# A change to a kernel

A Trainium2 kernel in Tile. Each change is traced through the code before it is run; then its result is given, and at the end why.

## The inputs

From the reference program:

~~~python
D_MODEL = 1024
BATCH = 1
SEQ = 512
DEPTH = 2
N_MIXERS = 2
D_PLE = 256
D_FF = 2816
RMS_EPS = 1e-6
SSD_EXPAND = 2
SSD_D_INNER = SSD_EXPAND * D_MODEL
SSD_HEAD_DIM = 64
SSD_HEADS = SSD_D_INNER // SSD_HEAD_DIM
SSD_GROUPS = 8
SSD_D_STATE = 128
SSD_CONV = 5
SSD_CHUNK = 128
SSD_BC = SSD_GROUPS * SSD_D_STATE
SSD_CONV_DIM = SSD_D_INNER + 4 * SSD_BC
SSD_IN_DIM = SSD_D_INNER + SSD_CONV_DIM + 2 * SSD_HEADS
GRID_W = 64
NA_HEAD_DIM = 64
NA_HEADS = D_MODEL // NA_HEAD_DIM
NA_WIN_ROWS = 8
NA_WIN_COLS = 16
NA_QBLOCK_COLS = 16
NA_KBLOCK_COLS = NA_QBLOCK_COLS + NA_WIN_COLS
NA_RPB_ROWS = 2 * NA_WIN_ROWS - 1
NA_RPB_COLS = 2 * NA_WIN_COLS - 1
N_SSD_LAYERS = (DEPTH + 1) // 2
N_NA_LAYERS = DEPTH // 2
kernel_name = "bidir_hybrid_ssd_natten_macaron"
~~~

The reference program's inputs, by name, type and shape:

~~~text
x: float32 [1, 512, 1024]
p: float32 [2, 1, 512, 256]
ffn1_norm: float32 [2, 1024]
ffn1_w_gu: float32 [2, 1024, 5632]
ffn1_w_down: float32 [2, 2816, 1024]
mix_norm: float32 [2, 1024]
ffn2_norm: float32 [2, 1024]
ffn2_w_gu: float32 [2, 1024, 5632]
ffn2_w_down: float32 [2, 2816, 1024]
ple_norm: float32 [2, 1024]
ple_w_gate: float32 [2, 1024, 1024]
ple_w_proj: float32 [2, 256, 1024]
ple_post_norm: float32 [2, 1024]
ssd_w_in: float32 [1, 1024, 8256]
ssd_conv_w: float32 [1, 5, 6144]
ssd_conv_b: float32 [1, 6144]
ssd_dt_bias: float32 [1, 2, 32]
ssd_a_log: float32 [1, 2, 32]
ssd_d: float32 [1, 32]
ssd_norm: float32 [1, 2048]
ssd_w_out: float32 [1, 2048, 1024]
na_w_qkv: float32 [1, 1024, 3072]
na_q_norm: float32 [1, 64]
na_k_norm: float32 [1, 64]
na_rpb: float32 [1, 16, 15, 31]
na_w_out: float32 [1, 1024, 1024]
~~~

## The kernel

This version passes the check below. Parts that the changes do not touch are left out, as marked.

~~~python
from contextlib import ExitStack
import concourse.bass as bass
import concourse.tile as tile
from concourse import mybir
from concourse._compat import with_exitstack
F32 = mybir.dt.float32
F32R = mybir.dt.float32r
I32 = mybir.dt.int32
AF = mybir.ActivationFunctionType
ALU = mybir.AluOpType
AX = mybir.AxisListType
P = 128
T = 512
D = 1024
KD = D // P
DEPTH = 2
FF = 2816
NF = FF // P
CHUNKS = ((0, 8), (8, 15), (15, 22))
EPS = 1e-6
NH = 32
NG = 8
NC = T // P
NEG = -1.0e30
SCRATCH = 1024
FILL = 12288 - 10016
C_G1, C_GM, C_G2, C_GP, C_GQ = 0, 16, 32, 48, 64
C_SN = 80
C_D = 96
C_CW = 112
C_CB = 352
C_DTB, C_NQ, C_NK = 400, 401, 402
C_N = 403
M_LE, M_GE, M_GT, M_LT, M_ID, M_BLK, M_SEL = 0, 128, 256, 384, 512, 640, 768
M_N = 896
KC0 = (0, 8, 24, 32)
VAR = (0, 1, 1, 2)
@with_exitstack
def trunk(ctx, tc, A, out):
    nc = tc.nc
    v, s, g, te, sy = nc.vector, nc.scalar, nc.gpsimd, nc.tensor, nc.sync
    cp = ctx.enter_context(tc.tile_pool(name="cp", bufs=1))
    sp = ctx.enter_context(tc.tile_pool(name="sp", bufs=12))
    fp = ctx.enter_context(tc.tile_pool(name="fp", bufs=1))
    v.memset(fp.tile([P, FILL // 4], F32, name="fill")[:, :1], 0.0)
    wp = ctx.enter_context(tc.tile_pool(name="wp", bufs=4))
    bp = ctx.enter_context(tc.tile_pool(name="bp", bufs=1))
    ps = ctx.enter_context(tc.tile_pool(name="ps", bufs=2, space=bass.MemoryType.PSUM))
    dp = ctx.enter_context(tc.tile_pool(name="dp", bufs=1, space=bass.MemoryType.DRAM))
    uid = [0]
    def nm(t):
        uid[0] += 1
        return f"{t}{uid[0]}"
    def sm(shape, dt=F32):
        return sp.tile([P] + list(shape), dt, name=nm("sm"), tag="sm", bufs=12)
    def slot(tag, bufs):
        return lambda: bp.tile([P, T], F32, name=nm(tag), tag=tag, bufs=bufs)
    hs, t2, sc, sq = slot("hs", 8), slot("t2", 7), slot("sc", 15), slot("sq", 4)
    def md(dt=F32):
        return bp.tile([P, 2, T], dt, name=nm("md"), tag="md", bufs=24)
    def xa(dt=F32R):
        return md(dt)
    def rt():
        return bp.tile([P, T], F32, name=nm("rt"), tag="rt", bufs=3)
    def bank(tag, bufs):
        return ps.tile([P, T], F32, name=nm("ps"), tag=tag, bufs=bufs)
    mm_bank = lambda: bank("mm", 5)
    px_bank = lambda: bank("px", 3)
    cst = cp.tile([P, C_N], F32, name="cst")
    h = [hs() for _ in range(KD)]
    msk = cp.tile([P, M_N], F32, name="msk")
    ones_d = cp.tile([P, P], F32, name="ones_d")
    v.memset(ones_d, 1.0 / D)
    warm = cp.tile([P, 1], F32, name="warm")
    ident = msk[:, M_ID:M_ID + P]
    def col(i):
        return cst[:, i:i + 1]
    def park(k):
        hd = dp.tile([P, T], F32, name=nm("hd"))
        sy.dma_start(out=hd, in_=h[k])
        h[k] = None
        return hd
    def fetch(k, hd):
        h[k] = hs()
        sy.dma_start(out=h[k], in_=hd)
    stop = A.get("stage", 4 * DEPTH)
    def plan():
        for i in range(stop):
            l, w = divmod(i, 4)
            if w in (0, 2):
                gu, dn = (A["w_gu1"][l], A["w_dn1"][l]) if w == 0 else (A["w_gu2"][l], A["w_dn2"][l])
                for c, (a, b) in enumerate(CHUNKS):
                    for f in range(a, b):
                        yield gu[f, 0]
                        yield gu[f, 1]
                    for a, b in CHUNKS[max(c - 1, 0):c] + CHUNKS[-1:] * (c == len(CHUNKS) - 1):
                        if w == 2 and b == NF:
                            for n in range(2):
                                yield A["w_proj"][l, n]
                        for d in range(KD):
                            yield dn[d, :, a * P:b * P]
            elif w == 3:
                for n in range(KD):
                    yield A["w_gate"][l, n]
            elif l % 2 == 0:
                for n in range(65):
                    yield A["w_in"][n]
                for x in range(2):
                    for d in range(KD):
                        yield A["w_out"][d, :, x * 1024:(x + 1) * 1024]
            else:
                for n in range(24):
                    yield A["w_qkv"][n]
                for d in range(KD):
                    yield A["w_ao"][d]
    todo, raws, ready = plan(), [], []
    def load_unit():
        src = next(todo, None)
        if src is not None:
            raw = wp.tile([P, 1024], F32, name=nm("wr"), tag="wr", bufs=4)
            n = src.shape[-1]
            sy.dma_start(out=raw[:, :n], in_=src)
            raws.append((raw, n))
    def split_unit():
        load_unit()
        if raws:
            raw, n = raws.pop(0)
            hi = wp.tile([P, 1024], F32R, name=nm("wh"), tag="wh", bufs=3)
            s.copy(out=hi[:, :n], in_=raw[:, :n])
            lo = wp.tile([P, 1024], F32R, name=nm("wl"), tag="wl", bufs=3)
            v.tensor_sub(out=lo[:, :n], in0=raw[:, :n], in1=hi[:, :n])
            ready.append((hi, lo))
    def unit():
        while len(ready) < 3 and (raws or not ready):
            split_unit()
        return ready.pop(0)
    def gemm(pt, w, pairs, first=True, last=True, off=0, cols=slice(0, T)):
        hi, lo = w
        n = len(pairs)
        for k, xp in enumerate(pairs):
            sl = slice((off + k) * P, (off + k + 1) * P)
            te.matmul(out=pt, lhsT=hi[:, sl], rhs=xp[:, 0, cols], start=first and k == 0, stop=False)
            te.matmul(out=pt, lhsT=hi[:, sl], rhs=xp[:, 1, cols], start=False, stop=False)
            te.matmul(out=pt, lhsT=lo[:, sl], rhs=xp[:, 0, cols], start=False, stop=last and k == n - 1)
    def split(dst, src, gain):
        if gain is None:
            cast = s.copy(out=dst[:, 0, :], in_=src)
            v.tensor_sub(out=dst[:, 1, :], in0=src, in1=dst[:, 0, :])
        else:
            cast = s.activation(out=dst[:, 0, :], in_=src, func=AF.Copy, scale=gain)
            v.scalar_tensor_tensor(out=dst[:, 1, :], in0=src, scalar=gain, in1=dst[:, 0, :],
                                   op0=ALU.mult, op1=ALU.subtract)
        return cast
    def newton_rsqrt(m, y, a):
        v.tensor_scalar(out=y.bitcast(I32), in0=m.bitcast(I32), scalar1=1, scalar2=None, op0=ALU.arith_shift_right)
        v.tensor_scalar(out=y.bitcast(I32), in0=y.bitcast(I32), scalar1=-1, scalar2=0x5F3759DF,
                        op0=ALU.mult, op1=ALU.add)
        for _ in range(3):
            v.tensor_mul(out=a, in0=y, in1=y)
            v.scalar_tensor_tensor(out=a, in0=a, scalar=-0.5, in1=m, op0=ALU.mult, op1=ALU.mult)
            v.scalar_tensor_tensor(out=y, in0=a, scalar=1.5, in1=y, op0=ALU.add, op1=ALU.mult)
    class SumSq:
        def __init__(self):
            self.acc = None
        def add(self, src, fast=False):
            q = sq()
            s.activation(out=q, in_=src, func=AF.Square)
            if self.acc is None:
                self.acc = q
            else:
                (v if fast else g).tensor_add(out=self.acc, in0=self.acc, in1=q)
        def rsqrt(self, scale=1.0, eps=EPS):
            pt = px_bank()
            te.matmul(out=pt, lhsT=ones_d, rhs=self.acc, start=True, stop=True)
            m, a, y = sc(), sc(), rt()
            v.tensor_scalar(out=m, in0=pt, scalar1=scale, scalar2=eps, op0=ALU.mult, op1=ALU.add)
            newton_rsqrt(m, y, a)
            return y
        def begin(self, scale=1.0, eps=EPS):
            pt = px_bank()
            for c in range(NC):
                te.matmul(out=pt[:, c:c + 1], lhsT=self.acc[:, c * P:(c + 1) * P], rhs=ones_d[:, :1],
                          start=True, stop=True)
            m, a, self.y = sm([NC]), sm([NC]), sm([NC])
            v.tensor_scalar(out=m, in0=pt[:, :NC], scalar1=scale, scalar2=eps, op0=ALU.mult, op1=ALU.add)
            newton_rsqrt(m, self.y, a)
        def end(self):
            pt = px_bank()
            for c in range(NC):
                te.matmul(out=pt[:, c * P:(c + 1) * P], lhsT=self.y[:, c:c + 1].to_broadcast([P, P]), rhs=ident,
                          start=True, stop=True)
            r = rt()
            s.copy(out=r, in_=pt)
            return r
    class Norm:
        def __init__(self, gain, alloc=xa):
            self.gain = gain
            self.alloc = alloc
            self.ss = SumSq()
            self.pairs = []
        def prep(self, k, count=True):
            pr = self.alloc()
            self.last_cast = split(pr, h[k], col(self.gain + k))
            self.pairs.append(pr)
            if count:
                self.count(k)
        def count(self, k):
            self.ss.add(h[k], fast=k == KD - 1)
        def factor(self):
            return self.ss.rsqrt()
        def begin(self, half=False):
            if half:
                self.ss.begin(4.0, 4.0 * EPS)
            else:
                self.ss.begin()
        def end(self):
            return self.ss.end()
    def ffn(norm, nxt, between=lambda: None, first=None):
        R = [None]
        mids = {}
        held = []
        def gate_up(f):
            pg, pu = mm_bank(), mm_bank()
            if first and f == 0:
                first(pg, pu, norm.pairs)
                held.append((f, pg, pu))
                return
            gemm(pg, unit(), norm.pairs)
            gemm(pu, unit(), norm.pairs)
            if R[0] is None:
                R[0] = norm.factor()
            held.append((f, pg, pu))
            while held:
                activate(*held.pop(0))
        def activate(f, pg, pu):
            gm = t2()
            v.tensor_mul(out=gm, in0=pg, in1=R[0])
            sg = sc()
            s.activation(out=sg, in_=gm, func=AF.Silu)
            um = t2()
            v.tensor_mul(out=um, in0=pu, in1=R[0])
            g.tensor_mul(out=um, in0=um, in1=sg)
            m = md(F32R)
            split(m, um, None)
            mids[f] = m
        def down(c, finish=None):
            a, b = CHUNKS[c]
            for d in range(KD):
                pt = mm_bank()
                gemm(pt, unit(), [mids[f] for f in range(a, b)])
                v.scalar_tensor_tensor(out=h[d], in0=pt, scalar=0.5, in1=h[d], op0=ALU.mult, op1=ALU.add)
                if c == len(CHUNKS) - 1:
                    nxt(d)
                if d == 2 and finish is not None:
                    finish()
        for c in range(len(CHUNKS)):
            for f in range(*CHUNKS[c]):
                gate_up(f)
            if c:
                down(c - 1)
        made = between()
        if made is None:
            down(len(CHUNKS) - 1)
            return
        down(len(CHUNKS) - 1, made[1])
        return made[0]
    def ple_proj(l):
        pt_ = xa(F32)
        sy.dma_start(out=pt_, in_=A["p"][l])
        prs = []
        for k in range(2):
            pr = xa()
            split(pr, pt_[:, k, :], None)
            prs.append(pr)
        ss = SumSq()
# ... lines 276 to 288 left out
        def finish():
            r3 = ss.rsqrt(4.0, 4.0 * EPS)
            for n in range(KD):
                v.scalar_tensor_tensor(out=pp[n], in0=pp[n], scalar=col(C_GQ + 8 * l + n), in1=r3,
                                       op0=ALU.mult, op1=ALU.mult)
        return pp, finish
    def ple(l, norm, pp, nxt):
        halves = (slice(0, T // 2), slice(T // 2, T))
        def gate(n, pt, R, cs):
            u = t2()[:, cs]
            v.tensor_mul(out=u, in0=pt, in1=R[:, cs])
            s.activation(out=u, in_=u, func=AF.Tanh)
            v.scalar_tensor_tensor(out=u, in0=u, scalar=1.0, in1=pp[n][:, cs], op0=ALU.add, op1=ALU.mult)
            v.tensor_add(out=h[n][:, cs], in0=h[n][:, cs], in1=u)
        R = None
        for n in range(KD):
# ... lines 305 to 318 left out
            if n == 1:
                R = norm.end()
# ... lines 321 to 325 left out
    def ssd(norm, nxt):
        ccw = cp.tile([P, 288], F32, name="ccw")
        v.tensor_scalar(out=ccw, in0=cst[:, C_CW:C_CW + 288], scalar1=0.5, scalar2=None, op0=ALU.mult)
        ea = cp.tile([P, 64], F32, name="ea")
        sy.dma_start(out=ea, in_=A["alog"].to_broadcast([P, 64]))
        tc.keep_in_program_order(s.activation(out=ea, in_=ea, func=AF.Exp))
        ones_t = cp.tile([P, P], F32, name="ones_t")
        v.memset(ones_t, 1.0)
        hk = list(h)
        hd = [park(k) for k in range(KD)]
# ... lines 336 to 340 left out
        R = norm.end()
# ... lines 342 to 346 left out
        cdec = cp.tile([P, 3, 2, 32], F32, name="cdec")
        crow = dp.tile([2, NH, T], F32, name="crow")
        vrow = dp.tile([2, NH, T], F32, name="vrow")
# ... lines 350 to 402 left out
        ydram = dp.tile([16, P, T], F32, name="ydram")
        ss = SumSq()
        def conv(src, ct, dst, raw):
            if raw:
                xb = t2()
# ... lines 408 to 438 left out
        def bc4(ap):
            return ap.unsqueeze(2).to_broadcast([P, 4, 64])
        def f4(ap):
            return ap.rearrange("p (a b) -> p a b", a=4)
        cs = lambda c: slice(c * P, (c + 1) * P)
        def expo(gi, j):
            hd, dr = 4 * gi + j // 2, j % 2
            cb = hs()
            sy.dma_start(out=cb, in_=crow[dr, hd:hd + 1, :].to_broadcast([P, T]))
            e = sc()
            for c in range(NC):
                s.activation(out=e[:, cs(c)], in_=cb[:, cs(c)], func=AF.Relu, scale=-1.0,
                             bias=cum[:, dr, c, hd:hd + 1])
            s.activation(out=e, in_=e, func=AF.Exp, scale=-1.0)
            return e
        def scan(gi, bt, ct_, xt, zt, e0):
            h0 = 4 * gi
            es = [e0]
            def masked(j):
                g.tensor_mul(out=es[j], in0=es[j], in1=cbm[j % 2])
# ... lines 459 to 536 left out
            def across(j):
                res = []
                for dr in range(2):
                    po = px_bank()
                    vb = hs()
                    for hh in range(2):
                        hd = h0 + 2 * j + hh
                        sy.dma_start(out=vb[hh * 64:(hh + 1) * 64, :],
                                     in_=vrow[dr, hd:hd + 1, :].to_broadcast([64, T]))
                    cc = (1, 2, 3) if dr == 0 else (0, 1, 2)
                    for c in cc:
                        st = c - 1 if dr == 0 else 2 - c
                        o = dr * 256 + j * P
                        te.matmul(out=po[:, cs(c)], lhsT=prev[st][:, o:o + P], rhs=ct_[:, dr, cs(c)],
                                  start=True, stop=True)
                    rg = slice(cc[0] * P, (cc[-1] + 1) * P)
                    v.tensor_mul(out=vb[:, rg], in0=po[:, rg], in1=vb[:, rg])
                    res.append((rg, vb))
                return res
            def gated(j, y, parts):
                for rg, vb in parts:
                    g.tensor_add(out=y[:, rg], in0=y[:, rg], in1=vb[:, rg])
                v.tensor_mul(out=y, in0=y, in1=zt[:, j, :])
                ss.add(y)
                if gi == NG - 1:
                    late.append(y)
                else:
                    sy.dma_start(out=ydram[2 * gi + j], in_=y)
            y = within(0)
            es.append(expo(gi, 5))
            masked(5)
            yield
            gated(0, y, across(0))
            es.append(expo(gi, 6))
            masked(6)
            yield
            es.append(expo(gi, 7))
            masked(7)
            parts = across(1)
            yield
            gated(1, within(1), parts)
            yield
        late = []
        def pairs_of(ks, alloc):
            res = []
            for k in ks:
                if k < 14:
                    yt = t2()
                    sy.dma_start(out=yt, in_=ydram[k])
                else:
                    yt = late[k - 14]
                pr = alloc()
                split(pr, yt, col(C_SN + k))
                res.append(pr)
            return res
        parts = []
        def out_half():
            prs = pairs_of(range(8), xa)
            for d in range(KD):
                pt = mm_bank()
                gemm(pt, unit(), prs)
                if d % 2 == 0:
                    m = md()
                s.copy(out=m[:, d % 2, :], in_=pt)
                parts.append(m[:, d % 2, :])
                yield
        for i, cur in enumerate(project(0)):
            if i == 2:
                steps()
        e0 = expo(0, 0)
        for gi in range(NG):
            beside = project(gi + 1) if gi + 1 < NG else out_half()
            sn = scan(gi, *cur, e0)
            for i, r in enumerate(beside):
                cur = r
                next(sn)
                if i == 6 and gi + 1 < NG:
                    e0 = expo(gi + 1, 0)
        prs = pairs_of(range(8, 16), lambda: md(F32R))
        pts = []
        r2 = None
        for d in range(KD):
            while len(pts) < 3 and d + len(pts) < KD:
                pts.append(mm_bank())
                gemm(pts[-1], unit(), prs)
                if r2 is None and len(pts) == 2:
                    ss.begin(0.5, 4.0 * EPS)
            if r2 is None:
                r2 = ss.end()
            pt = pts.pop(0)
            old = sc()
            sy.dma_start(out=old, in_=hd[d])
            u = t2()
            v.tensor_add(out=u, in0=pt, in1=parts[d])
            g.tensor_mul(out=u, in0=u, in1=r2)
            h[d] = hs()
            rows = "p (r c) -> p r c"
            v.tensor_add(out=h[d].rearrange("p (c r) -> p r c", c=64), in0=old.rearrange(rows, c=64),
                         in1=u.rearrange(rows, c=64))
            nxt(d)
    def attention(norm, nxt):
        hd = [park(k) for k in range(KD)]
        gqk = cp.tile([P, 1], F32, name="gqk")
        v.scalar_tensor_tensor(out=gqk, in0=col(C_NQ), scalar=0.125, in1=col(C_NK), op0=ALU.mult, op1=ALU.mult)
        kz = []
        R = None
        def keys(js):
            nonlocal R
            kst = px_bank()
            raw = []
            for j in js:
                pt = mm_bank()
                gemm(pt, unit(), norm.pairs)
                if R is None:
                    R = norm.factor()
                if j % 2 == 0:
                    kt = md()
                kj = kt[:, j % 2, :]
                v.tensor_mul(out=kj, in0=pt, in1=R)
                q = t2()
                s.activation(out=q, in_=kj, func=AF.Square)
                o = M_SEL + 16 * j + 2 * js[0]
                te.matmul(out=kst[:8], lhsT=msk[:, o:o + 8], rhs=q, start=j == js[0], stop=j == js[-1])
                raw.append(kj)
            m, rk, ra = sc(), sc(), sc()
            v.tensor_scalar(out=m[:8], in0=kst[:8], scalar1=EPS, scalar2=None, op0=ALU.add)
            newton_rsqrt(m[:8], rk[:8], ra[:8])
            rkd = dp.tile([8, T], F32, name=nm("rkd"))
            sy.dma_start(out=rkd, in_=rk[:8])
            for i in range(4):
                rb = sc()
                for a in range(2):
                    r_ = slice(a * 64, (a + 1) * 64)
                    sy.dma_start(out=rb[r_], in_=rkd[2 * i + a:2 * i + a + 1, :].to_broadcast([64, T]))
                kn = hs()
                v.scalar_tensor_tensor(out=kn, in0=raw[i], scalar=gqk, in1=rb, op0=ALU.mult, op1=ALU.mult)
                kz.append(kn)
        def stack_keys(j):
            res = []
            for a in range(2):
                kk = md(F32R)
                src = kz[j][a * 64:(a + 1) * 64, :]
                own, other = slice(a * 64, (a + 1) * 64), slice((1 - a) * 64, (2 - a) * 64)
                s.copy(out=kk[own, 0, :], in_=src)
                s.copy(out=kk[other, 0, :], in_=src)
                for x in (own, other):
                    v.tensor_sub(out=kk[x, 1, :], in0=src, in1=kk[own, 0, :])
                res.append(kk)
            return res
        def stack_queries(qb):
            res = []
            for a in range(2):
                qq = bp.tile([P, T], F32R, name=nm("t2"), tag="t2", bufs=7)
                own, other = slice(a * 64, (a + 1) * 64), slice((1 - a) * 64, (2 - a) * 64)
                s.copy(out=qq[own], in_=qb[own])
                v.tensor_sub(out=qq[other], in0=qb[own], in1=qq[own])
                res.append(qq)
            return res
        made = {}
        def half_gemm(pt, w, half):
            gemm(pt, w, norm.pairs[4 * half:4 * half + 4], first=half == 0, last=half == 1, off=4 * half)
        def project(j):
            bias = []
            for a in range(2):
                bt = md().rearrange("p x k -> p (x k)")[:, :768].rearrange("p (x k) -> p x k", x=3)
                sy.dma_start(out=bt, in_=A["bias"][j, :, 3 * a:3 * a + 3, :])
                bias.append(bt)
            pt, w = mm_bank(), unit()
            half_gemm(pt, w, 0)
            ks = stack_keys(j)
            yield
            half_gemm(pt, w, 1)
            qb = t2()
            v.tensor_mul(out=qb, in0=pt, in1=R)
            qq = sc()
            s.activation(out=qq, in_=qb, func=AF.Square)
            qs = stack_queries(qb)
            yield
            pt, w = mm_bank(), unit()
            half_gemm(pt, w, 0)
            pq = px_bank()
            for b in range(4):
                bs = slice(b * P, (b + 1) * P)
                te.matmul(out=pq[:, bs], lhsT=qq[:, bs], rhs=msk[:, M_BLK:M_BLK + P], start=True, stop=True)
            mq, rq = sm([8]), sm([8])
            v.tensor_scalar(out=mq, in0=pq.rearrange("p (x y) -> p x y", y=64)[:, :, 0], scalar1=EPS, scalar2=None,
                            op0=ALU.add)
            newton_rsqrt(mq, rq, sm([8]))
            yield
            half_gemm(pt, w, 1)
            vt = t2()
            v.tensor_mul(out=vt, in0=pt, in1=R)
            made[j] = (bias, qs, ks, rq, vt)
            yield
        opr = [None] * 8
        def attend(j):
            bias, qs, ks, rq, vt = made.pop(j)
            st, pT = {}, {}
            vk = None
            po = None
            def scores(b):
                pscore = px_bank()
                for a in range(2):
                    for x in range(2):
                        te.matmul(out=pscore[:, a * 256:(a + 1) * 256], lhsT=qs[a][:, b * P:(b + 1) * P],
                                  rhs=ks[a][:, x, KC0[b] * 8:KC0[b] * 8 + 256], start=x == 0, stop=x == 1)
                x = st[b] = sc()
                for a in range(2):
                    sl = slice(a * 256, (a + 1) * 256)
                    v.scalar_tensor_tensor(out=x[:, sl], in0=pscore[:, sl], scalar=rq[:, 2 * b + a:2 * b + a + 1],
                                           in1=bias[a][:, VAR[b], :], op0=ALU.mult, op1=ALU.add)
                mx, su = sm([2]), sm([2])
                v.tensor_reduce(out=mx, in_=x.rearrange("p (a k) -> p a k", a=2), axis=AX.X, op=ALU.max)
                v.tensor_scalar(out=mx, in0=mx, scalar1=-1.0, scalar2=None, op0=ALU.mult)
                for a in range(2):
                    sl = slice(a * 256, (a + 1) * 256)
                    s.activation(out=x[:, sl], in_=x[:, sl], func=AF.Exp, bias=mx[:, a:a + 1],
                                 accum_out=su[:, a:a + 1])
                v.reciprocal(out=su, in_=su)
                for a in range(2):
                    sl = slice(a * 256, (a + 1) * 256)
                    v.tensor_scalar(out=x[:, sl], in0=x[:, sl], scalar1=su[:, a:a + 1], scalar2=None, op0=ALU.mult)
            def values():
                vk_ = md()
                for half in range(2):
                    pv = px_bank()
                    for i in range(4):
                        b, u = 2 * half + i // 2, i % 2
                        k0 = KC0[b] * 8 + u * P
                        te.transpose(out=pv[:, i * P:(i + 1) * P], in_=vt[:, k0:k0 + P], identity=ident)
                    s.copy(out=vk_[:, half, :], in_=pv)
                return vk_.rearrange("p x (i d) -> p (x i) d", d=P)
            def turn(b):
                pp = px_bank()
                x = st.pop(b)
                for i in range(4):
                    te.transpose(out=pp[:, i * P:(i + 1) * P], in_=x[:, i * P:(i + 1) * P], identity=ident)
                y = pT[b] = sc()
                s.copy(out=y, in_=pp)
            def weigh(b):
                y = pT.pop(b)
                for a in range(2):
                    for u in range(2):
                        i = 2 * a + u
                        te.matmul(out=po[a * 64:(a + 1) * 64, b * P:(b + 1) * P],
                                  lhsT=vk[:, 2 * b + u, a * 64:(a + 1) * 64], rhs=y[:, i * P:(i + 1) * P],
                                  start=u == 0, stop=u == 1)
            for t in range(7):
                if t < 4:
                    scores(t)
                if t == 0:
                    vk = values()
                if 2 <= t < 6:
                    turn(t - 2)
                if t == 3:
                    po = px_bank()
                if t >= 3:
                    weigh(t - 3)
                if t == 6:
                    op = opr[j] = md(F32R)
                    split(op, po, None)
                yield
        outs = []
        def out_start():
            for d in range(4):
                pt, w = mm_bank(), unit()
                gemm(pt, w, opr[:3], last=False)
                yield
                gemm(pt, w, opr[3:6], first=False, last=False, off=3)
                outs.append((pt, w))
                yield
        keys(range(4))
        keys(range(4, 8))
        live = []
        for j in range(9):
            beside = project(j) if j < 8 else out_start()
            for _ in beside:
                for x in list(live):
                    if next(x, 0) == 0:
                        live.remove(x)
            if j < 8:
                live.append(attend(j))
        for x in live:
            list(x)
        for d in range(KD):
            if d < 4:
                pt, w = outs[d]
                gemm(pt, w, opr[6:], first=False, off=6)
            else:
                pt = mm_bank()
                gemm(pt, unit(), opr)
            fetch(d, hd[d])
            v.tensor_add(out=h[d], in0=pt, in1=h[d])
            nxt(d)
    done = lambda d: sy.dma_start(out=out[:, d, :], in_=h[d])
    gains = [c + 8 * l for l in range(DEPTH) for c in (C_G1, C_GM, C_G2, C_GP)]
    n = Norm(C_G1)
    begun = [(next(todo),) + tuple(wp.tile([P, 1024], dt, name=nm(t), tag=t, bufs=b)
                                   for t, dt, b in (("wr", F32, 4), ("wh", F32R, 3), ("wl", F32R, 3)))
             for _ in range(2)]
    wcols = (slice(0, 512), slice(512, 1024))
    s.dma_start(out=cst[:, :C_GM], in_=A["cst"][:, :C_GM])
    s.activation(out=warm, in_=ones_d[:, 0:1], func=AF.Silu)
    for k in range(KD):
        sy.dma_start(out=h[k], in_=A["x"][:, k, :])
        if k in (0, 3):
            for src, raw, hi, lo in begun:
                sy.dma_start(out=raw[:, wcols[k // 3]], in_=src[:, wcols[k // 3]])
    load_unit()
    load_unit()
    sy.dma_start(out=cst[:, C_GM:], in_=A["cst"][:, C_GM:])
    sy.dma_start(out=msk, in_=A["msk"])
    for k in range(KD):
        n.prep(k, False)
        if k in (0, 3):
            for src, raw, hi, lo in begun:
                sl = wcols[k // 3]
                s.copy(out=hi[:, sl], in_=raw[:, sl])
                last_lo = v.tensor_sub(out=lo[:, sl], in0=raw[:, sl], in1=hi[:, sl])
    def first(pg, pu, pairs):
        for k in range(KD):
            for pt, (src, raw, hi, lo) in zip((pg, pu), begun):
                gemm(pt, (hi, lo), pairs[k:k + 1], first=k == 0, last=k == KD - 1, off=k)
        with tc.issue_after(n.last_cast.ins):
            for k in range(KD):
                n.count(k)
    for i in range(stop):
        l, w = divmod(i, 4)
        last = i == stop - 1
        m = None if last else Norm(gains[i + 1], (lambda: md(F32R)) if w == 2 else xa)
        nxt = done if last else m.prep
        if w == 0:
            ffn(n, nxt, first=first if i == 0 else None)
        elif w == 1:
            (ssd if l % 2 == 0 else attention)(n, nxt)
        elif w == 2:
            pp = ffn(n, nxt, lambda: ple_proj(l))
        else:
            ple(l, n, pp, nxt)
        n = m
def prepare(inp):
    import numpy as np
    def units(w):
        k, n = w.shape[0] // P, w.shape[1] // P
        return w.reshape(k, P, n, P).transpose(2, 1, 0, 3).reshape(n, P, k * P)
    f = {k: np.asarray(a) for k, a in inp.items()}
    o = {}
    o["x"] = f["x"][0].T.reshape(KD, P, T).transpose(1, 0, 2)
    p = f["p"][:, 0].reshape(DEPTH, 8, 64, 2, P)
    o["p"] = p.transpose(0, 4, 3, 2, 1).reshape(DEPTH, P, 2, T)
# ... lines 887 to 894 left out
    wi = units(np.concatenate([wi, np.zeros((D, 64), wi.dtype)], 1))
    order = [64]
    for gi in range(NG):
        order += [32 + gi, 48 + gi, 40 + gi, 56 + gi, 16 + 2 * gi, 17 + 2 * gi, 2 * gi, 2 * gi + 1]
    o["w_in"] = wi[order]
    o["w_out"] = units(f["ssd_w_out"][0])
    wq = units(f["na_w_qkv"][0])
    order = list(range(8, 16))
    for j in range(8):
        order += [j, 16 + j]
    o["w_qkv"] = wq[order]
    o["w_ao"] = units(f["na_w_out"][0])
    cst = np.zeros((P, C_N), np.float32)
# ... lines 908 to 935 left out
    qi, r, kj, kr = np.ix_(np.arange(16), np.arange(8), np.arange(32), np.arange(8))
# ... lines 937 to 946 left out
def kernel(**inputs):
# ... lines 948 to 952 left out
    A = {k[3:-5]: nc.dram_tensor(k, a.shape, mybir.dt.from_np(a.dtype), kind="ExternalInput").ap()
         for k, a in arrays.items()}
    out = nc.dram_tensor("out_0_dram", (P, KD, T), F32, kind="ExternalOutput").ap()
# ... lines 956 to 961 left out
~~~

## The check

Each version is built for the chip and then run in the instruction-level simulator with its race detector on. The run must end, and the outputs must be finite and agree with the reference within bounds. A version can fail by a data race, a semaphore race, a deadlock, NaN or inf, wrong values, a read of memory that it has not written, or a refusal by the build. The simulator fills memory that was never written with NaN and refuses most reads of bytes that still belong to an earlier tile. Tile gives a tile its slot at its first write; tiles of one tag take their slots in the order in which the code first writes them, while other ready work may be reordered; a deadlock over slots is found when the kernel is built.

## Change 1, to the kernel above

~~~diff
--- before.py
+++ after.py
@@ -113,7 +113,7 @@
                     yield A["w_qkv"][n]
                 for d in range(KD):
                     yield A["w_ao"][d]
-    todo, raws, ready = plan(), [], []
+    todo, raws, ready, splits = plan(), [], [], []
     def load_unit():
         src = next(todo, None)
         if src is not None:
@@ -126,7 +126,7 @@
         if raws:
             raw, n = raws.pop(0)
             hi = wp.tile([P, 1024], F32R, name=nm("wh"), tag="wh", bufs=3)
-            s.copy(out=hi[:, :n], in_=raw[:, :n])
+            splits.append(s.copy(out=hi[:, :n], in_=raw[:, :n]))
             lo = wp.tile([P, 1024], F32R, name=nm("wl"), tag="wl", bufs=3)
             v.tensor_sub(out=lo[:, :n], in0=raw[:, :n], in1=hi[:, :n])
             ready.append((hi, lo))
@@ -204,8 +204,8 @@
             self.pairs.append(pr)
             if count:
                 self.count(k)
-        def count(self, k):
-            self.ss.add(h[k], fast=k == KD - 1)
+        def count(self, k, fast=False):
+            self.ss.add(h[k], fast=fast or k == KD - 1)
         def factor(self):
             return self.ss.rsqrt()
         def begin(self, half=False):
@@ -220,12 +220,21 @@
         mids = {}
         held = []
         def gate_up(f):
-            pg, pu = mm_bank(), mm_bank()
-            if first and f == 0:
-                first(pg, pu, norm.pairs)
+            pg = mm_bank()
+            if not (first and R[0] is None and f == 2):
+                pu = mm_bank()
+            if first and f < 2:
                 held.append((f, pg, pu))
+                if f == 1:
+                    first([p for x in held for p in x[1:]], norm.pairs)
+                    norm.begin()
                 return
             gemm(pg, unit(), norm.pairs)
+            if first and R[0] is None:
+                R[0] = norm.end()
+                while held:
+                    activate(*held.pop(0))
+                pu = mm_bank()
             gemm(pu, unit(), norm.pairs)
             if R[0] is None:
                 R[0] = norm.factor()
@@ -580,12 +589,12 @@
         def pairs_of(ks, alloc):
             res = []
             for k in ks:
+                pr = alloc()
                 if k < 14:
-                    yt = t2()
+                    yt = pr[:, 1, :].bitcast(F32)
                     sy.dma_start(out=yt, in_=ydram[k])
                 else:
                     yt = late[k - 14]
-                pr = alloc()
                 split(pr, yt, col(C_SN + k))
                 res.append(pr)
             return res
@@ -623,15 +632,17 @@
                     ss.begin(0.5, 4.0 * EPS)
             if r2 is None:
                 r2 = ss.end()
+                for k in range(KD):
+                    old = sc()
+                    sy.dma_start(out=old, in_=hd[k])
+                    g.tensor_mul(out=parts[k], in0=parts[k], in1=r2)
+                    g.tensor_add(out=parts[k], in0=parts[k], in1=old)
             pt = pts.pop(0)
-            old = sc()
-            sy.dma_start(out=old, in_=hd[d])
             u = t2()
-            v.tensor_add(out=u, in0=pt, in1=parts[d])
-            g.tensor_mul(out=u, in0=u, in1=r2)
+            v.tensor_mul(out=u, in0=pt, in1=r2)
             h[d] = hs()
             rows = "p (r c) -> p r c"
-            v.tensor_add(out=h[d].rearrange("p (c r) -> p r c", c=64), in0=old.rearrange(rows, c=64),
+            v.tensor_add(out=h[d].rearrange("p (c r) -> p r c", c=64), in0=parts[d].rearrange(rows, c=64),
                          in1=u.rearrange(rows, c=64))
             nxt(d)
     def attention(norm, nxt):
@@ -668,30 +679,10 @@
                 for a in range(2):
                     r_ = slice(a * 64, (a + 1) * 64)
                     sy.dma_start(out=rb[r_], in_=rkd[2 * i + a:2 * i + a + 1, :].to_broadcast([64, T]))
-                kn = hs()
-                v.scalar_tensor_tensor(out=kn, in0=raw[i], scalar=gqk, in1=rb, op0=ALU.mult, op1=ALU.mult)
+                v.scalar_tensor_tensor(out=rb, in0=raw[i], scalar=gqk, in1=rb, op0=ALU.mult, op1=ALU.mult)
+                kn = md(F32R)
+                split(kn, rb, None)
                 kz.append(kn)
-        def stack_keys(j):
-            res = []
-            for a in range(2):
-                kk = md(F32R)
-                src = kz[j][a * 64:(a + 1) * 64, :]
-                own, other = slice(a * 64, (a + 1) * 64), slice((1 - a) * 64, (2 - a) * 64)
-                s.copy(out=kk[own, 0, :], in_=src)
-                s.copy(out=kk[other, 0, :], in_=src)
-                for x in (own, other):
-                    v.tensor_sub(out=kk[x, 1, :], in0=src, in1=kk[own, 0, :])
-                res.append(kk)
-            return res
-        def stack_queries(qb):
-            res = []
-            for a in range(2):
-                qq = bp.tile([P, T], F32R, name=nm("t2"), tag="t2", bufs=7)
-                own, other = slice(a * 64, (a + 1) * 64), slice((1 - a) * 64, (2 - a) * 64)
-                s.copy(out=qq[own], in_=qb[own])
-                v.tensor_sub(out=qq[other], in0=qb[own], in1=qq[own])
-                res.append(qq)
-            return res
         made = {}
         def half_gemm(pt, w, half):
             gemm(pt, w, norm.pairs[4 * half:4 * half + 4], first=half == 0, last=half == 1, off=4 * half)
@@ -703,14 +694,15 @@
                 bias.append(bt)
             pt, w = mm_bank(), unit()
             half_gemm(pt, w, 0)
-            ks = stack_keys(j)
             yield
             half_gemm(pt, w, 1)
             qb = t2()
             v.tensor_mul(out=qb, in0=pt, in1=R)
             qq = sc()
             s.activation(out=qq, in_=qb, func=AF.Square)
-            qs = stack_queries(qb)
+            qs = [bp.tile([P, T], F32R, name=nm("hs"), tag="hs", bufs=8) for _ in range(2)]
+            s.copy(out=qs[0], in_=qb)
+            v.tensor_sub(out=qs[1], in0=qb, in1=qs[0])
             yield
             pt, w = mm_bank(), unit()
             half_gemm(pt, w, 0)
@@ -726,20 +718,20 @@
             half_gemm(pt, w, 1)
             vt = t2()
             v.tensor_mul(out=vt, in0=pt, in1=R)
-            made[j] = (bias, qs, ks, rq, vt)
+            made[j] = (bias, qs, kz[j], rq, vt)
             yield
         opr = [None] * 8
         def attend(j):
-            bias, qs, ks, rq, vt = made.pop(j)
+            bias, qs, kj, rq, vt = made.pop(j)
             st, pT = {}, {}
-            vk = None
-            po = None
             def scores(b):
                 pscore = px_bank()
-                for a in range(2):
-                    for x in range(2):
-                        te.matmul(out=pscore[:, a * 256:(a + 1) * 256], lhsT=qs[a][:, b * P:(b + 1) * P],
-                                  rhs=ks[a][:, x, KC0[b] * 8:KC0[b] * 8 + 256], start=x == 0, stop=x == 1)
+                for i, (x, y) in enumerate(((0, 0), (0, 1), (1, 0))):
+                    for a in range(2):
+                        r_ = slice(a * 64, (a + 1) * 64)
+                        te.matmul(out=pscore[:, a * 256:(a + 1) * 256], lhsT=qs[x][r_, b * P:(b + 1) * P],
+                                  rhs=kj[r_, y, KC0[b] * 8:KC0[b] * 8 + 256], start=i == 0 and a == 0,
+                                  stop=i == 2 and a == 1)
                 x = st[b] = sc()
                 for a in range(2):
                     sl = slice(a * 256, (a + 1) * 256)
@@ -755,17 +747,16 @@
                 v.reciprocal(out=su, in_=su)
                 for a in range(2):
                     sl = slice(a * 256, (a + 1) * 256)
-                    v.tensor_scalar(out=x[:, sl], in0=x[:, sl], scalar1=su[:, a:a + 1], scalar2=None, op0=ALU.mult)
-            def values():
-                vk_ = md()
-                for half in range(2):
-                    pv = px_bank()
-                    for i in range(4):
-                        b, u = 2 * half + i // 2, i % 2
-                        k0 = KC0[b] * 8 + u * P
-                        te.transpose(out=pv[:, i * P:(i + 1) * P], in_=vt[:, k0:k0 + P], identity=ident)
-                    s.copy(out=vk_[:, half, :], in_=pv)
-                return vk_.rearrange("p x (i d) -> p (x i) d", d=P)
+                    g.tensor_scalar(out=x[:, sl], in0=x[:, sl], scalar1=su[:, a:a + 1], scalar2=None, op0=ALU.mult)
+            vk_ = md()
+            def values(half):
+                pv = px_bank()
+                for i in range(4):
+                    b, u = 2 * half + i // 2, i % 2
+                    k0 = KC0[b] * 8 + u * P
+                    te.transpose(out=pv[:, i * P:(i + 1) * P], in_=vt[:, k0:k0 + P], identity=ident)
+                s.copy(out=vk_[:, half, :], in_=pv)
+            vk = vk_.rearrange("p x (i d) -> p (x i) d", d=P)
             def turn(b):
                 pp = px_bank()
                 x = st.pop(b)
@@ -773,29 +764,29 @@
                     te.transpose(out=pp[:, i * P:(i + 1) * P], in_=x[:, i * P:(i + 1) * P], identity=ident)
                 y = pT[b] = sc()
                 s.copy(out=y, in_=pp)
-            def weigh(b):
-                y = pT.pop(b)
-                for a in range(2):
+            def weigh(po):
+                for b in range(4):
+                    y = pT.pop(b)
                     for u in range(2):
-                        i = 2 * a + u
-                        te.matmul(out=po[a * 64:(a + 1) * 64, b * P:(b + 1) * P],
-                                  lhsT=vk[:, 2 * b + u, a * 64:(a + 1) * 64], rhs=y[:, i * P:(i + 1) * P],
-                                  start=u == 0, stop=u == 1)
-            for t in range(7):
-                if t < 4:
-                    scores(t)
-                if t == 0:
-                    vk = values()
-                if 2 <= t < 6:
-                    turn(t - 2)
-                if t == 3:
-                    po = px_bank()
-                if t >= 3:
-                    weigh(t - 3)
-                if t == 6:
-                    op = opr[j] = md(F32R)
-                    split(op, po, None)
+                        for a in range(2):
+                            i = 2 * a + u
+                            te.matmul(out=po[a * 64:(a + 1) * 64, b * P:(b + 1) * P],
+                                      lhsT=vk[:, 2 * b + u, a * 64:(a + 1) * 64], rhs=y[:, i * P:(i + 1) * P],
+                                      start=b == 0 and u == 0, stop=b == 3 and u == 1)
+            for x in range(2):
+                scores(2 * x)
+                scores(2 * x + 1)
+                values(x)
                 yield
+            for x in range(2):
+                turn(2 * x)
+                turn(2 * x + 1)
+                yield
+            po = px_bank()
+            weigh(po)
+            op = opr[j] = md(F32R)
+            split(op, po, None)
+            yield
         outs = []
         def out_start():
             for d in range(4):
@@ -831,35 +822,52 @@
     done = lambda d: sy.dma_start(out=out[:, d, :], in_=h[d])
     gains = [c + 8 * l for l in range(DEPTH) for c in (C_G1, C_GM, C_G2, C_GP)]
     n = Norm(C_G1)
-    begun = [(next(todo),) + tuple(wp.tile([P, 1024], dt, name=nm(t), tag=t, bufs=b)
-                                   for t, dt, b in (("wr", F32, 4), ("wh", F32R, 3), ("wl", F32R, 3)))
-             for _ in range(2)]
-    wcols = (slice(0, 512), slice(512, 1024))
+    begun = [(next(todo), wp.tile([P, 1024], F32, name=nm("wr"), tag="wr", bufs=4)) +
+             tuple(md(F32R).rearrange("p a b -> p (a b)") for _ in range(2)) for _ in range(4)]
     s.dma_start(out=cst[:, :C_GM], in_=A["cst"][:, :C_GM])
     s.activation(out=warm, in_=ones_d[:, 0:1], func=AF.Silu)
-    for k in range(KD):
-        sy.dma_start(out=h[k], in_=A["x"][:, k, :])
-        if k in (0, 3):
-            for src, raw, hi, lo in begun:
-                sy.dma_start(out=raw[:, wcols[k // 3]], in_=src[:, wcols[k // 3]])
-    load_unit()
-    load_unit()
+    def half(x):
+        return slice(512 * x, 512 * x + 512)
+    def bring(u, x):
+        sy.dma_start(out=begun[u][1][:, half(x)], in_=begun[u][0][:, half(x)])
+    def cut(u, x):
+        src, raw, hi, lo = begun[u]
+        cast = s.copy(out=hi[:, half(x)], in_=raw[:, half(x)])
+        v.tensor_sub(out=lo[:, half(x)], in0=raw[:, half(x)], in1=hi[:, half(x)])
+        return cast
+    order = (0, (0, 0), (1, 0), 1, (2, 0), (3, 0), 2, 3, (0, 1), (1, 1), 4, 5, (2, 1), (3, 1), 6, 7)
+    for o in order:
+        if isinstance(o, int):
+            sy.dma_start(out=h[o], in_=A["x"][:, o, :])
+        else:
+            bring(*o)
+    for _ in range(3):
+        load_unit()
     sy.dma_start(out=cst[:, C_GM:], in_=A["cst"][:, C_GM:])
     sy.dma_start(out=msk, in_=A["msk"])
-    for k in range(KD):
-        n.prep(k, False)
-        if k in (0, 3):
-            for src, raw, hi, lo in begun:
-                sl = wcols[k // 3]
-                s.copy(out=hi[:, sl], in_=raw[:, sl])
-                last_lo = v.tensor_sub(out=lo[:, sl], in0=raw[:, sl], in1=hi[:, sl])
-    def first(pg, pu, pairs):
-        for k in range(KD):
-            for pt, (src, raw, hi, lo) in zip((pg, pu), begun):
-                gemm(pt, (hi, lo), pairs[k:k + 1], first=k == 0, last=k == KD - 1, off=k)
-        with tc.issue_after(n.last_cast.ins):
+    for o in order:
+        if isinstance(o, int):
+            n.prep(o, False)
+        else:
+            last_cut = cut(*o)
+    def first(pts, pairs):
+        done_ = [0] * 4
+        here, cut_ = 0, [0] * 4
+        for o in order:
+            if isinstance(o, int):
+                here = o + 1
+            else:
+                cut_[o[0]] += 1
+            for u in range(4):
+                while done_[u] < min(here, 4 * cut_[u]):
+                    k = done_[u]
+                    gemm(pts[u], begun[u][2:], pairs[k:k + 1], first=k == 0, last=k == KD - 1, off=k)
+                    done_[u] += 1
+        while len(ready) < 3:
+            split_unit()
+        with tc.issue_after(splits[-1].ins):
             for k in range(KD):
-                n.count(k)
+                n.count(k, True)
     for i in range(stop):
         l, w = divmod(i, 4)
         last = i == stop - 1
~~~

### Trace

1. Hunks in order.
- `splits` list added; `split_unit` records each ScalarE `s.copy` into `hi`.
- `count` gains `fast`, which moves `tensor_add` to VectorE.
- `gate_up`: f=0,1 hold four `mm` banks; `first` and `norm.begin()` run at f=1; at f=2 `pu` is taken after `norm.end()`.
- `pairs_of`: the DMA from `ydram[k]` lands in `pr[:, 1, :].bitcast(F32)`.
- SSD tail: `parts[k]` scaled and summed on GpSimd; `u = pt*r2` on VectorE.
- `keys`: `kn` becomes an `md(F32R)` hi/lo pair; `stack_keys` and `stack_queries` removed.
- `project`: `qs` are two F32R tiles of tag `hs`.
- `scores`: six K=64 matmuls into one `px` bank; the normalising multiply moves to GpSimd.
- `values(half)`, `weigh(po)` and a five-yield `attend`.
- Start-up: four `begun` units (raw in `wr`, hi and lo in `md`), `order`, new `first`.

2. Start-up slots. The four `begun` raws fill `wr` (4 slots). Three `load_unit()` tiles need slots freed by `cut`, and the `cst[:, C_GM:]` and `msk` DMAs follow them on `sy`. Is there a cycle? `cut` reads only `raw` and `hi`. `n.prep` reads `h[k]` and columns 0..7 of `cst`, loaded by `s.dma_start` over `[:C_GM]`. Neither needs the later DMAs, so the raws free. `md` holds 8 + 8 = 16 of 24.

3. `first`. After `0,(0,0)`: unit 0 does k=0. After `(0,1)`: `here`=4, unit 0 has done k=0..3, `cut_`=2 lifts the bound to 8. After `7`: every unit reaches `done_`=8. `hi[:, k*128:]` for k≥4 is read only after its second `cut`. `pts` is pg0, pu0, pg1, pu1 and `plan()` yields gu[0,0], gu[0,1], gu[1,0], gu[1,1], which matches. Three `split_unit` calls fill `wh` and `wl` (3 each). A fourth `hi`, made in `unit()` at the `pu` gemm of f=2, needs the slot of unit 0, whose readers (the `pg` gemm) are issued earlier.

4. `mm` banks at f=2. Four are held and `pg` is the fifth. `activate` reads all four before `pu = mm_bank()`, so the sixth tile finds a slot. `begin()` uses scale 1.0 and EPS, as `factor()` does; `end` reads `ident`, loaded in step 2.

5. `pairs_of`. The DMA is F32 to F32 through the bitcast, so `sy` does no cast. `s.activation` reads `pr[:,1]` and writes `pr[:,0]`. The `scalar_tensor_tensor` reads `pr[:,0]`, so it follows that read, and then overwrites `pr[:,1]` element for element. Whether the builder objects to an F32 write into an F32R tile, the Trainium skill does not say; the final writer of the bytes the matmul reads has an F32R output.

6. SSD tail. `pt*r2 + (parts*r2 + old)` equals the former `(pt+parts)*r2 + old`. All eight `parts` are SBUF, legal for GpSimd, and are updated at d=0 before the first `v.tensor_add`. The slot counts inside `project` and `scan` of `ssd` are left out.

7. Attention slots. `md` during the second `keys`: 8 norm pairs + 4 `kn` + 2 `kt` + 4 `kn` = 18. Generator timing: `attend(0)` takes four steps during j=1 and its fifth at the first yield of j=2. At that point: pairs 8, `kz[2..7]` 6, `vk_`(0), `bias`(1) 2, `kz[1]`, `bias`(2) 2, `vk_`(1), `opr[0]` = 22, within 24; each later trip trades a `kz` for an `opr`. `hs` is free after `park`, and `qs` needs at most 4 of 8. `sc` holds about 9 of 15. In the last round `out_start` yields 8 times: `attend(6)` ends at yield 1, before `opr[3:6]` is read, and `attend(7)` ends at yield 5, before `opr[6:]`.

8. `scores`, accumulation flags. Sequence for b=0: (i0,a0) columns 0..255 with start; (i0,a1) columns 256..511 without; then four adds. The Trainium skill, "PSUM — Partial Sum Buffer", states that a first matmul clears the written-bits of the whole bank on the quadrants it writes, and that a later group on disjoint columns overwrites where bits are clear. The output has 128 partitions, so all four quadrants are cleared and the sums hi·hi + hi·lo + lo·hi come out right if the writes do not collide.

9. `scores`, row tiles. `lhsT=qs[x][r_, ...]` and `rhs=kj[r_, y, ...]` start at partition 0 for a=0 and partition 64 for a=1, each with K=64. The Trainium skill, "TensorE: Matmul & The Clock Gate", states that the row tile comes from the operands' start partition and that matmuls in distinct row groups run concurrently. So a=0 is the row tile at 0 and a=1 the row tile at 64. Both write `pscore`, one `[128, 512]` F32 tile of 2 KiB per partition, which is one bank, on partitions 0..127. The six matmuls alternate tiles 0, 64, 0, 64, 0, 64 back to back with 256 columns each. Does anything separate them? (i0,a0) and (i0,a1) write disjoint columns and read disjoint partitions. No other engine's instruction lies between them, and Tile gives two TensorE instructions queue order only. The Trainium skill, "PSUM — Partial Sum Buffer", states that two TensorE writes from different row tiles into one bank and quadrant collide, and that software must synchronise them. In-order start and completion do not prevent the overlap. The removed `stack_keys` and `stack_queries` kept K=128, a single row tile, and that protection goes with them. This is a PSUM bank conflict, first met at `scores(0)` of `attend(0)` and repeated in all 32 calls.

10. Remaining places. `weigh`: `lhsT=vk[:, ...]` and `rhs=y` span 128 partitions, one row tile; a=0 writes quadrants 0-1, a=1 quadrants 2-3, each started once at b=0,u=0. Later b overwrite fresh columns at u=0 and add at u=1. `g.tensor_scalar` has only SBUF operands, and `su` is written by `accum_out` and `reciprocal` first. `values(0)` and `values(1)` write both halves of `vk_` before `weigh`. In `keys`, `rb` is filled by two 64-partition DMAs before its in-place update.

11. Weighing. The start-up, SSD and slot changes close in steps 2 to 7. The F32 DMA into an F32R pair (step 5) is an open point with no rule against it on the printed lines. The conflict of step 9 is fixed by the instruction stream and does not depend on the schedule. Forecast: the version should fail as a data race, a PSUM bank conflict between row tiles 0 and 64 on `pscore`.

Verdict before the run: it fails with a data race (chance of passing: 17 in 100).

### Result

The version failed with a data race.

~~~text
PsumBankConflict: PSUM bank conflict (core 0): PE WRITE(ps2358_13591) and the earlier PE WRITE(ps2358_13591) both use PSUM bank 7, partitions 0-31, and nothing orders them: the earlier instruction is PE instruction #7894 and engine PE is only synchronized with PE instructions through #7871. PSUM collision: two Tensor Engine matmuls from different row tiles (stationary operands at SBUF partitions 0 and 64, tiling mode 64x128) write the same PSUM bank quadrant (partitions 0-127 and 0-127) without ordering. The PE array runs different row tiles of one tiling mode concurrently; on trn2 this is NRT error 1004 (PSUM_COLLISION) at 4 or more fp32 columns per matmul and silently wrong sums at 1-2 columns.
Prior Instruction I-13592 :  PE Matmult out=[dt.float32@ps2358_13591_set:[[512, 128], [1, 256]]] in=[dt.float32r@md2290_13259_set:[[1024, 64], [1, 256]], dt.float32r@hs2340_13510_set:[[512, 64], [1, 128]]] start_tensor_calc=True stop_tensor_calc=False tile_size=(64, 128) tile_position=(0, 0) 
Current Instruction I-13593 :  PE Matmult out=[dt.float32@ps2358_13591_set+256:[[512, 128], [1, 256]]] in=[dt.float32r@md2290_13259_set+65536:[[1024, 64], [1, 256]], dt.float32r@hs2340_13510_set+32768:[[512, 64], [1, 128]]] start_tensor_calc=False stop_tensor_calc=False tile_size=(64, 128) tile_position=(64, 0) 
~~~

## Trying a fix

Step 9 found it. I-13592 (tile_position (0, 0)) and I-13593 (tile_position (64, 0), output at +256) are the `a` = 0 and `a` = 1 matmuls into one `pscore`, ps2358 in bank 7. Here each row tile gets its own bank; `weigh` uses one row tile, so it stays.

~~~diff
--- before.py
+++ after.py
@@ -726,15 +726,14 @@
             st, pT = {}, {}
             def scores(b):
-                pscore = px_bank()
+                pscore = [px_bank(), px_bank()]
                 for i, (x, y) in enumerate(((0, 0), (0, 1), (1, 0))):
                     for a in range(2):
                         r_ = slice(a * 64, (a + 1) * 64)
-                        te.matmul(out=pscore[:, a * 256:(a + 1) * 256], lhsT=qs[x][r_, b * P:(b + 1) * P],
-                                  rhs=kj[r_, y, KC0[b] * 8:KC0[b] * 8 + 256], start=i == 0 and a == 0,
-                                  stop=i == 2 and a == 1)
+                        te.matmul(out=pscore[a][:, :256], lhsT=qs[x][r_, b * P:(b + 1) * P],
+                                  rhs=kj[r_, y, KC0[b] * 8:KC0[b] * 8 + 256], start=i == 0, stop=i == 2)
                 x = st[b] = sc()
                 for a in range(2):
                     sl = slice(a * 256, (a + 1) * 256)
-                    v.scalar_tensor_tensor(out=x[:, sl], in0=pscore[:, sl], scalar=rq[:, 2 * b + a:2 * b + a + 1],
+                    v.scalar_tensor_tensor(out=x[:, sl], in0=pscore[a][:, :256], scalar=rq[:, 2 * b + a:2 * b + a + 1],
                                            in1=bias[a][:, VAR[b], :], op0=ALU.mult, op1=ALU.add)
                 mx, su = sm([2]), sm([2])
~~~

Row tiles 0 and 64 now write different banks, each opened by its own start. A `scores` call holds two of the three `px` slots; its VectorE reads free them, and `pq`, `pv`, `pp` and `po` are read in the step that makes them, so no slot cycle should arise. A reused bank waits for its reader, which waited for the matmuls. The remaining risk is a fault in later attention code, which the stopped run never reached. Chance of passing: 86 in 100.

The patched version passed the check.

The run confirms that the bank conflict is gone and that no second fault shows in the check; the patched version was not run on a chip. The patch cures the fault: the two row tiles now write different banks. Each `scores` call takes two of the three `px` slots where one served before. The change otherwise stands, and no other printed place needs mending. The start-up and SSD hunks were not tested alone.

## Why change 1 failed

The Trainium skill, "PSUM — Partial Sum Buffer", gives the rule that decides the case: TensorE writes from different row tiles must not use one bank and quadrant without ordering. Before the change, `stack_keys` and `stack_queries` made both operands span 128 partitions, so there was one row tile.

A chip would be harmed: the skill page reports error 1004 from 4 fp32 columns per matmul, and these write 256.

The trace in hindsight. Step 9 decided it, and it holds.

In step 3, the 8 in "`cut_`=2 lifts the bound to 8" is the limit from the cuts, `4 * cut_[u]`; the loop's own bound, `min(here, 4 * cut_[u])`, is still 4 at that point.

The totals 16, 18, 22 and 32 recount correctly. Step 7's "about 9 of 15" for `sc` was an estimate, not a count. Step 6 left the slots of the unprinted `project` and the only partly printed `scan` unchecked and said so.

Step 5's doubt is settled for the check: the patched version keeps the F32 DMA into `pr[:, 1, :].bitcast(F32)` and passes. On a chip this is not run.

To carry over. When a change slices matmul operands to fewer than 128 partitions, read off each matmul's start partition and check that no two matmuls of different row tiles of one tiling mode write one PSUM bank and quadrant with nothing to order them. Separate banks are one cure. Disjoint columns of one bank on the same quadrants are not: such writes can still collide.
